# A change to a kernel

A Trainium2 kernel in raw Bass. Each change is traced through the code before it is run; then its result is given, and at the end why.

## The inputs

From the reference program:

~~~python
D_MODEL = 2048
BATCH = 1
SEQ = 512
DEPTH = 1
CTX_LEN = 256
GRID_W = 64
EPS = 1e-6
MIX_W = D_MODEL
HY_W = D_MODEL // 4
MLA_HEADS = 8
MLA_DN = 128
MLA_DR = 64
MLA_DV = 128
MLA_W = MLA_HEADS * MLA_DV
Q_RANK = D_MODEL // 4
KV_RANK = D_MODEL // 8
POOL_W = D_MODEL // 4
POOL_WINDOWS = (2, 4, 8, 16)
N_POOL_GROUPS = len(POOL_WINDOWS)
POOL_GROUP = POOL_W // N_POOL_GROUPS
SHORT_CONV = 3
FILTER_EMB = 33
FILTER_BANDS = (FILTER_EMB - 1) // 2
FILTER_HIDDEN = 64
DECAY_TARGET = 1e-2
FAST_DECAY = 0.3
SLOW_DECAY = 1.5
ROPE_BASE = 10000.0
Q_BLOCK = 128
ATTN_SCALE = (MLA_DN + MLA_DR) ** -0.5
OFF_HY = 0
OFF_HY_G = OFF_HY + 3 * HY_W
OFF_Q = OFF_HY_G + HY_W
OFF_KV = OFF_Q + Q_RANK
OFF_KR = OFF_KV + KV_RANK
OFF_MLA_G = OFF_KR + MLA_DR
OFF_POOL = OFF_MLA_G + MLA_W
OFF_POOL_G = OFF_POOL + POOL_W
N_IN = OFF_POOL_G + POOL_W
kernel_name = "hybrid_hyena_mla_pool_prefix_dit"
~~~

The reference program's inputs, by name, type and shape:

~~~text
x: float32 [1, 512, 2048]
c: float32 [1, 2048]
ctx: float32 [1, 256, 2048]
c_ctx: float32 [2048]
norm_g: float32 [1, 2048]
w_ada: float32 [1, 2048, 6144]
b_ada: float32 [1, 6144]
w_in: float32 [1, 2048, 4928]
hy_conv_w: float32 [1, 3, 1536]
hy_conv_b: float32 [1, 1536]
hf_w1: float32 [1, 33, 64]
hf_b1: float32 [1, 64]
hf_freq: float32 [1, 64]
hf_w2: float32 [1, 64, 64]
hf_b2: float32 [1, 64]
hf_w3: float32 [1, 64, 2048]
hy_bias: float32 [1, 2, 512]
q_norm_g: float32 [1, 512]
w_uq: float32 [1, 512, 1536]
kv_norm_g: float32 [1, 256]
w_ukv: float32 [1, 256, 2048]
w_pool: float32 [1, 4, 128, 128]
pool_scale: float32 [1, 512]
w_out: float32 [1, 2048, 2048]
final_norm_g: float32 [2048]
~~~

## The kernel

This version passes the check below. Parts that the changes do not touch are left out, as marked.

~~~python
import math
from contextlib import ExitStack
import numpy as np
import concourse.bass as bass
from concourse import mybir
F32 = mybir.dt.float32
F32R = mybir.dt.float32r
ALU = mybir.AluOpType
ACT = mybir.ActivationFunctionType
AX = mybir.AxisListType
P = 128
D = 2048
KT = D // P
L = 512
LC = 256
LK = L + LC
EPS = 1e-6
HEADS, DN, DR, DV = 8, 128, 64, 128
SCALE = (DN + DR) ** -0.5
HF = L // 2
P_BSH, P_BSC, P_NG = 0, 16, 32
P_CW, P_CB, P_HB, P_QG, P_KG, P_PS = 48, 84, 96, 104, 108, 110
N_PAR = 114
T_POOL, T_Q = 13, 17
U_KV = 21 * L
U_COLS = U_KV + 3 * LK
A_TILES = 5
B_GROUPS = 17
CH = 4
KW = 3
TF, TC = (4, 20), (9, 25)
NEIGHBOURS = (2, 2, 8, 8, 10, 10, 18, 19, 26, 26, 30, 34)
GATES = 39
INVERSE, UNTURNED = (6, 9), (7, 10)
X_STEPS = (0, 2, 4, 5, 7, 8, 9, 10)
EARLY, LATE = 2, 12
def block_of(k):
    return k + (k >= LATE)
def shifts_of(k):
    return (k + 1 if k >= LATE else LATE - 1 + k if k < EARLY else k - 1)
MAGIC = 1.5 * 2.0 ** 23
TWO_PI = (6.28125, 0.0019340515136719, 1.2556659e-06)
PI_MAX = 3.1415925
def backbone(nc, mem, t, out):
    U, UG, at = mem["U"], mem["UG"], mem["at"]
    ident, ones, eps = mem["ident"], mem["ones"], mem["eps"]
    with ExitStack() as ctx:
        def alloc(name, cols, dt=F32):
            return ctx.enter_context(nc.sbuf_tensor(name, [P, cols], dt))
        def sem(name):
            return ctx.enter_context(nc.semaphore(name))
        first_in, silu_c = alloc("first_in", 2 * KT + 131 + N_PAR + 2), alloc("silu_c", 2 * KT)
        cond, hf = first_in[:, 0:2 * KT], first_in[:, 2 * KT:2 * KT + 131]
        par, comb = first_in[:, 2 * KT + 131:2 * KT + 131 + N_PAR], first_in[:, 2 * KT + 131 + N_PAR:]
        mod, scale_bias = alloc("mod", 4 * KT), alloc("scale_bias", KT)
        nrm, small, shift_cols = alloc("nrm", 8), alloc("hy_small", 8), alloc("shift_cols", 8)
        psum = ctx.enter_context(nc.psum_tensor("pp", [P, 8, 512], F32))
        ps = [psum[:, i, :] for i in range(8)]
        AW = A_TILES * P
        FREE = 43.75
        h_hi, h_lo = at("h_hi", FREE, KT * L, F32R), at("h_lo", FREE + 16, KT * L, F32R)
        wb_hi = at("w_hi", FREE + 32, 2 * 1024, F32R)
        wb_raw, wb_lo = at("w_raw", FREE + 36, KW * 1024), at("w_lo", FREE + 36, KW * 1024, F32R)
        TAB, TMP = FREE + 42, FREE + 54
        c_in_place, tmp, rstd, rstd_c = at("c_raw", TAB, KT * LC), at("h_tmp", TAB + 8, 2 * LK), at("rstd", TAB + 11, L), at("rstd_c", TMP, LC)
        a_hi, a_lo = at("a_hi", FREE + 14, 2 * L, F32R), at("a_lo", FREE + 30, 2 * L, F32R)
        spread = at("silu_spread", FREE + 13, 32 * KT)
        shift_x, shift_c = at("shift_x", TMP + 0.5, AW), at("shift_c", TMP + 1.75, 3 * P)
        rows = at("mod_rows", TMP + 2.5, 256)
        ada = [at(f"ada_raw{s}", p, 4096) for s, p in enumerate((16, 24, FREE + 32))]
        wa_raw_ = at("wa_raw", 32, 2 * AW)
        wa_first = at("wa_first", FREE + 25, EARLY * AW)
        c_hi, c_lo = at("hc_hi", 34.5, 2 * LC, F32R), at("hc_lo", 35.5, 2 * LC, F32R)
        wa_hi, wa_lo = at("wa_hi", 36.5, 2 * AW, F32R), at("wa_lo", 39, 2 * AW, F32R)
        fwd_hi, fwd_raw, fwd_lo = at("fwd_hi", TAB, 1536, F32R), at("fwd_raw", TAB + 4, 1536), at("fwd_lo", TAB + 4, 1536, F32R)
        inv_hi, inv_raw, inv_lo = at("inv_hi", TAB + 3, L, F32R), at("inv_raw", TAB + 7, L), at("inv_lo", TAB + 7, L, F32R)
        by_time = [at(f"y_by_time{x}", p, L) for x, p in enumerate((TAB + 8, TAB + 10))]
        last_hi, last_raw, last_lo = at("last_hi", 42.75, 256, F32R), at("last_raw", 43.25, 256), at("last_lo", 43.25, 256, F32R)
        T = at("temps", TMP, 5 * L)
        K = at("spectrum", 8, 8 * L)
        Z = at("z_spec", 24, 4 * L)
        h2 = at("filter_hidden", 28, L, F32R)
        steps_ = at("filter_steps", FREE, 4 * L)
        feats, arg, turns = steps_[0:33, 0:L], steps_[0:64, L:2 * L], steps_[0:64, 3 * L:4 * L]
        sines = (steps_[0:64, 2 * L:3 * L], at("filter_sine", 42.75, L)[0:64, :])
        tap_hi, tap_lo = at("tap_hi", 29, 4 * L, F32R), at("tap_lo", 33, 4 * L, F32R)
        g_hi, g_lo = at("g_hi", 29, 4 * L, F32R), at("g_lo", 33, 4 * L, F32R)
        w3_raw, w3_lo, w3_hi = at("w3_raw", 0, 2 * L), at("w3_lo", 0, 2 * L, F32R), at("w3_hi", 2, 2 * L, F32R)
        zt_hi, zt_lo = at("zt_hi", 0, 2 * L, F32R), at("zt_lo", 2, 2 * L, F32R)
        gate_raw, gate_acc = at("w_gate_raw", TAB, 4096), at("gate_acc", TAB + 8, 2048)
        gate_hi, gate_lo = at("gate_hi", TAB, 2048, F32R), at("gate_lo", TAB + 8, 2048, F32R)
        head_raw, wh_lo_, wh_hi_ = at("wh_raw", FREE, 2560), at("wh_lo", FREE + 5, 2560, F32R), at("wh_hi", FREE + 16, 2560, F32R)
        q_hi, q_lo = at("q_hi", FREE + 10, 2 * L, F32R), at("q_lo", FREE + 12, 2 * L, F32R)
        qr = at("q_rope", FREE + 14, 2 * L, F32R)
        k_hi, k_lo = at("k_hi", FREE + 21, 2 * LK, F32R), at("k_lo", FREE + 24, 2 * LK, F32R)
        v_hi, v_lo = at("v_hi", FREE + 27, 6 * 256, F32R), at("v_lo", FREE + 30, 6 * 256, F32R)
        pt_hi, pt_lo = at("pt_hi", FREE + 33, 6 * L, F32R), at("pt_lo", TAB + 10, 6 * L, F32R)
        qn_hi, qn_lo = at("qn_hi", TAB, 4 * L, F32R), at("qn_lo", 16 + T_Q, 4 * L, F32R)
        kv_hi, kv_lo = at("kv_hi", TAB + 4, 2 * LK, F32R), at("kv_lo", 37, 2 * LK, F32R)
        kr_hi, kr_lo = at("kr_hi", TAB + 7, LK, F32R), (at("kr_lo0", 40, LK, F32R), at("kr_lo1", TAB + 8.5, LK, F32R))
        wp, edge, st = at("w_pool", TMP + 4, 4 * P), at("edge", 24.75, 64), at("softmax_stats", 24.875, 16)
        m_lo = at("m_lo", 0, KT * L, F32R)
        m_hi = [at(f"m_hi{k}", p, L, F32R) for k, p in enumerate(
            [TAB + i for i in range(7)] + [FREE + 39, FREE + 40, FREE + 41, FREE + 20, FREE + 9] + [16 + T_Q + i for i in range(4)])]
        wo_places = (FREE, FREE + 5, FREE + 10)
        wo_raw = [at(f"wo_raw{i}", p, 2048) for i, p in enumerate(wo_places)]
        wo_low_ = [at(f"wo_lo{i}", p, 2048, F32R) for i, p in enumerate(wo_places)]
        wo_high_ = [at("wo_hi0", 19, 2048, F32R), at("wo_hi1", FREE + 16, 2048, F32R)]
        gate_rows_, gain, y_out = at("gate_rows", 25, D), at("gain", TAB + 10, D), at("y", FREE + 21, 4 * D)
        out_tmp, ss, rs = at("out_tmp", TAB + 14, L), at("row_sums", TAB + 15, 16), at("row_scale", TAB + 15.25, 12)
        def x_tile(k):
            return UG[:, bass.ts(k, L)]
        def c_tile(k):
            return c_in_place[:, bass.ts(k, LC)]
        def wa_raw(j):
            return (wa_first if j < EARLY else wa_raw_)[:, (j % 2) * AW:(j % 2 + 1) * AW]
        def lane(x, s, n=1024, pitch=1024):
            return x[:, s * pitch:s * pitch + n]
        def tmp_of(i):
# ... lines 120 to 192 left out
        ada_in = [sem(f"ada_in{s}") for s in range(3)]
# ... lines 194 to 198 left out
        c_in = [sem(f"c_in{i}") for i in range(2)]
        csq, csum_done, row_sums, a_scaled = sem("ctx_sq"), sem("ctx_sum"), sem("weight_row_sums"), sem("a_scaled")
        a_hi_done, a_lo_done = sem("a_hi_done"), sem("a_lo_done")
        root_done = sem("root_done")
        ada_mm, rows_done, comb_mm = sem("ada_mm"), sem("rows_done"), sem("comb_mm")
        mod_done, mod_scale, first_x_in, scaled = sem("mod_done"), sem("mod_scale"), sem("first_x_in"), sem("scaled")
        h_hi_done, h_lo_done = sem("h_hi_done"), sem("h_lo_done")
        wa_hi_done, wa_lo_done = sem("wa_hi_done"), sem("wa_lo_done")
        mmA_done, evA_done = sem("mmA_done"), sem("evA_done")
        wb_hi_done, wb_lo_done = sem("wb_hi_done"), sem("wb_lo_done")
        ev_done, mmc_done, tile_mm = sem("ev_done"), sem("mmc_done"), sem("tile_mm")
        tab_in, hf_in, feat_in, w3_in = sem("tab_in"), sem("half_in"), sem("feat_in"), sem("w3_in")
        dec_in = [sem(f"decay_in{s}") for s in range(2)]
        fixed_hi, fixed_lo = sem("fixed_hi"), sem("fixed_lo")
        mlp_mm, mlp_arg, mlp_sin = sem("mlp_mm"), sem("mlp_arg"), sem("mlp_sin")
        conv_done, centre_done = sem("conv_done"), sem("centre_done")
        taps_mm, taps_mul, taps_sum, taps_hi, taps_sq, taps_lo = (sem(n) for n in (
            "taps_mm", "taps_mul", "taps_sum", "taps_hi", "taps_sq", "taps_lo"))
        sq_sum, norm_mm, norm_root, norm_done = sem("sq_sum"), sem("norm_mm"), sem("norm_root"), sem("norm_done")
        spec_mm, k_even, k_done = sem("spec_mm"), sem("k_even"), sem("k_done")
        tr_done, zt_hi_done, zt_lo_done = sem("tr_done"), sem("zt_hi_done"), sem("zt_lo_done")
        f_mm, f_odd, f_done = sem("f_mm"), sem("f_odd"), sem("f_done")
        mirror_done, g_sum, g_hi_done, g_lo_done = (sem(n) for n in (
            "mirror_done", "g_sum", "g_hi_done", "g_lo_done"))
        by_time_done = sem("by_time_done")
        i_mm, bias_done, y_done = sem("i_mm"), sem("bias_done"), sem("y_done")
        step, pool_step = sem("dve_step_p"), sem("pool_step_p")
        rope_in, wq_in, wk_in, wv_in = sem("rope_in"), sem("query_w_in"), sem("key_w_in"), sem("value_w_in")
        nsq_done, nsum_done, sum_mm = sem("norm_sq_done"), sem("norm_sum_done"), sem("norm_sum_mm")
        swap_in, gate_cut = sem("swap_in"), sem("gate_cut")
        kr_done, kr_cut = sem("kr_done"), sem("kr_cut")
        nrm_done, nrm_hi, nrm_lo = sem("nrm_done_a"), sem("nrm_hi"), sem("nrm_lo")
        wh_hi, wh_lo = sem("wh_hi_done"), sem("wh_lo_done")
        q_mm, q_hi_done, q_lo_done = sem("q_mm"), sem("q_hi_done"), sem("q_lo_done")
        k_mm, k_hi_done, k_lo_done = sem("key_mm"), sem("k_hi_done"), sem("k_lo_done")
        v_mm, v_hi_done, v_lo_done = sem("v_mm"), sem("v_hi_done"), sem("v_lo_done")
        r_mm, qr_copy, qr_sin, qr_rot = (sem(n) for n in ("r_mm", "qr_copy", "qr_sin", "qr_rot"))
        qr_hi, qr_lo = sem("qr_hi"), sem("qr_lo")
        s_mm, max_done, e_done, p_done = sem("s_mm"), sem("max_done"), sem("e_done"), sem("p_done")
        t_mm, pt_hi_done, pt_lo_done, pv_mm, o_done = sem("t_mm"), sem("pt_hi_done"), sem("pt_lo_done"), sem("pv_mm"), sem("o_done")
        pool_done, pool_mm, pool_out = sem("pool_done"), sem("pool_mm"), sem("pool_out")
        rope_step, st_max, st_rec = sem("dve_step_a"), sem("st_max"), sem("st_rec")
        xr_in = sem("x_rows_and_gain_in")
        wo_in = [sem(f"wo_in{s}") for s in range(3)]
        mix_hi, mix_lo, gate_out = sem("mix_hi"), sem("mix_lo"), sem("gate_out")
        wo_hi, wo_lo, wo_mm, mm_done = sem("wo_hi_done"), sem("wo_lo_done"), sem("wo_mm"), sem("wo_bank_mm")
        oscaled, res_done, osq_done, fin_done, stored = (sem("out_scaled"), sem("y_done_o"), sem("sq_done_o"),
                                                                     sem("fin_done"), sem("stored"))
        wo_gated, row_sum, row_scale, gained, fin_act = sem("wo_gated"), sem("row_sum"), sem("row_scale_done"), sem("gained"), sem("fin_act")
        def out_chunk_done(eng, n):
            if n % 4 == 3:
                eng.wait_ge(mm_done, n + 1)
            else:
                eng.wait_ge(wo_mm, 3 * (n // 4) + n % 4 + 1)
        def x_there(eng, k):
            if k == 0:
                eng.wait_ge(first_x_in, 16)
            else:
                eng.wait_ge(x_in[k // 2 % 4], 16 * (k // 8) + 16)
        def c_there(eng, k):
            eng.wait_ge(c_in[k // 2 % 2], 16 * (k // 4) + 16)
        def chunk_done(eng, n):
            if n % 4 == 3:
                eng.wait_ge(tile_mm, 2 * (n // 4) + 2)
            else:
                eng.wait_ge(mmc_done, 3 * (n // 4) + n % 4 + 1)
        block = ctx.enter_context(nc.Block())
        @block.sync
        def _(eng):
            eng.dma_start(first_in[:], t["first"]).then_inc(cond_in, 16)
            def load_x(p):
                if p >= 4:
                    eng.wait_ge(sq_done, 2 * p - 6)
                a = p * 1024 if p else L
                eng.dma_start(UG[:, a:(p + 1) * 1024], t["xT"][:, a:(p + 1) * 1024]).then_inc(x_in[p % 4], 16)
            def load_c(p):
                if p >= 2:
                    eng.wait_ge(csq, 2 * p - 2)
                eng.dma_start(c_in_place[:, p * L:(p + 1) * L], t["cT"][:, p * L:(p + 1) * L]).then_inc(c_in[p % 2], 16)
            def load_ada(b):
                if b >= 3:
                    eng.wait_ge(ada_mm, b - 2)
                dst, src = (ada[b % 3][:, 0:2048], t["w_scale"][b]) if b < EARLY else (ada[b % 3][:], t["w_ada"][b - EARLY])
                eng.dma_start(dst, src).then_inc(ada_in[b % 3], 16)
            def load_wa(j):
                if j >= 2:
                    eng.wait_ge(wa_lo_done, j - 1)
                if j >= EARLY + 2:
                    eng.wait_ge(row_sums, shifts_of(j - 2))
                eng.dma_start(wa_raw(j)[:, 0:AW - DR], t["wa"][j, :, :]).then_inc(wa_in[j % 2], 16)
            eng.dma_start(ada[0][:, 0:1024], t["w_scale"][0, :, 0:1024]).then_inc(ada_in[0], 16)
            eng.dma_start(ada[0][:, 1024:2048], t["w_scale"][0, :, 1024:2048]).then_inc(hf_in, 16)
            load_wa(0)
            eng.dma_start(UG[:, 0:L], t["xT"][:, 0:L]).then_inc(first_x_in, 16)
            load_c(0)
            load_ada(1)
            load_x(0)
            load_wa(1)
            for j in range(2, KT):
                if j == LATE:
                    load_ada(LATE)
                load_ada(block_of(j))
                if j % 2 == 0:
                    load_c(j // 2)
                load_wa(j)
                if j in X_STEPS:
                    load_x(X_STEPS.index(j))
            def swap_rows(dst, src):
                eng.dma_start(dst[0::2, :], src[1::2, :]).then_inc(swap_in, 16)
                eng.dma_start(dst[1::2, :], src[0::2, :]).then_inc(swap_in, 16)
            def swap_queries(p):
                eng.wait_ge(qr_copy, p + 1)
                if p:
                    eng.wait_ge(qr_sin, p)
                swap_rows(q_swapped[:], ta)
            def load_b(n):
                if n >= KW:
                    chunk_done(eng, n - KW)
                eng.dma_start(lane(wb_raw, n % KW), t["wb"][n, :, :]).then_inc(wb_in[n % KW], 16)
            def load_decay(e):
                eng.dma_start(decay(e), t["decay"][e % 5, :, :]).then_inc(dec_in[e % 2], 16)
            def load_w3(o):
                eng.dma_start(w3_raw[:], t["w3"][o, :, :]).then_inc(w3_in, 16)
            eng.wait_ge(ada_mm, KT - 1)
            for n in range(KW):
                load_b(n)
            load_decay(0)
            load_decay(1)
            eng.wait_ge(scaled, 4)
            load_w3(0)
            eng.wait_ge(a_lo_done, 2 * KT)
            eng.wait_ge(csum_done, KT)
            eng.dma_start(fwd_raw[:], t["tables"][:, 0:1536]).then_inc(tab_in, 16)
            for n in range(KW, 4 * B_GROUPS):
                load_b(n)
                slot = n - 2
                if slot == 1:
                    eng.wait_ge(mlp_sin, 4)
                    eng.dma_start(last_raw[:], t["tables"][:, 2048:2304]).then_inc(tab_in, 16)
                if slot == 10:
                    eng.wait_ge(h_lo_done, KT)
                    eng.wait_ge(fixed_hi, 2)
                    eng.dma_start(inv_raw[:], t["tables"][:, 1536:2048]).then_inc(tab_in, 16)
                for o in range(2):
                    for l in range(1, 4):
                        if slot == TF[o] + l:
                            eng.wait_ge(taps_mul, 4 * o + l)
                            load_decay(5 * o + l + 1)
                if slot == TC[0] + 4:
                    eng.wait_ge(f_mm, 4)
                    load_w3(1)
                if slot == TC[0] + 9:
                    eng.wait_ge(g_sum, 8)
                    load_decay(5)
                    load_decay(6)
                if slot == 40:
                    eng.wait_ge(y_done, 12)
                    for dst, name in ((rope_c, "rope_c"), (rope_s, "rope_s"), (wp[:], "w_pool"), (edge[:], "edge")):
                        eng.dma_start(dst, t[name]).then_inc(rope_in, 16)
                k = slot - GATES + 1
                if 0 <= k < KT:
                    if k >= 2:
                        eng.wait_ge(row_sums, KT + k - 1)
                    elif k == 0:
                        eng.wait_ge(i_mm, 16)
                    eng.dma_start(gate_raw[:, (k % 2) * 2048:(k % 2 + 1) * 2048], t["w_gate"][k, :, :]).then_inc(gate_in[k % 2], 16)
                if slot == 46:
# ... lines 366 to 496 left out
        def _(eng):
# ... lines 498 to 520 left out
            def token_root(r):
                eng.wait_ge(sum_mm, r + 1)
                eng.activation(tmp[:, r * LC:(r + 1) * LC], ps[7][:, 256:512], ACT.Sqrt, bias=eps[:, 0:1], scale=1.0 / D).then_inc(root_done, 1)
# ... lines 524 to 530 left out
            def rows_out(b):
                eng.wait_ge(ada_mm, b + 1)
                a = P if b < EARLY else 0
# ... lines 534 to 537 left out
            def modulation(j):
# ... lines 539 to 543 left out
                if j >= EARLY:
                    shift_of(j, 0)
            def late_shifts():
                eng.wait_ge(comb_mm, LATE + 1)
                for k in range(EARLY):
# ... lines 549 to 570 left out
            for j in range(KT - 1):
# ... lines 572 to 596 left out
                if j + 2 == LATE:
                    rows_out(LATE)
# ... lines 599 to 712 left out
            def context_root():
                eng.wait_ge(sum_mm, 4)
                eng.activation(prob(1)[:, 0:L], ps[4][:], ACT.Sqrt, bias=eps[:, 0:1], scale=1.0 / 256)
                eng.activation(prob(1)[:, L:LK], ps[5][:, 0:LC], ACT.Sqrt, bias=eps[:, 0:1], scale=1.0 / 256).then_inc(root_done, 1)
# ... lines 717 to 722 left out
            def query_root():
                eng.wait_ge(sum_mm, 5)
                eng.activation(tb, ps[4][:], ACT.Sqrt, bias=eps[:, 0:1], scale=1.0 / 512).then_inc(root_done, 1)
# ... lines 726 to 818 left out
            eng.activation(shift_cols[:], ps[7][:, 256:264], ACT.Copy).then_inc(root_done, 1)
            tokens(6)
            tokens(7)
            eng.wait_ge(root_done, 3)
# ... lines 823 to 825 left out
            for n in range(4 * B_GROUPS):
# ... lines 827 to 830 left out
                if n == 0:
                    eng.activation(tmp[:, L:LK], ps[7][:, 0:256], ACT.Sqrt, bias=eps[:, 0:1], scale=1.0 / D).then_inc(root_done, 1)
# ... lines 833 to 966 left out
            for tok in range(4):
# ... lines 968 to 970 left out
                eng.activation(rs[:, 3 * tok + 1:3 * tok + 2], ss[:, 4 * tok + 3:4 * tok + 4], ACT.Sqrt, bias=rs[:, 3 * tok:3 * tok + 1],
                               scale=1.0 / D).then_inc(root_done, 1)
# ... lines 973 to 982 left out
        def _(eng):
# ... lines 984 to 1006 left out
            def shifted(j):
# ... lines 1008 to 1010 left out
                if j == EARLY:
                    eng.memset(shift_x[:, AW - DR:AW], 0.0)
                    eng.memset(shift_c[:, 3 * P - DR:3 * P], 0.0)
                for dst, x, sh in ((shift_x[:, 0:AW - DR], w[:, 0:AW - DR], mod[:, 4 * j:4 * j + 1]),
                                   (shift_c[:, 0:3 * P - DR], w[:, 2 * P:AW - DR], mod[:, 4 * j + 1:4 * j + 2])):
                    if j == EARLY:
                        ins = eng.tensor_scalar(dst, x, sh, None, ALU.mult)
                    else:
                        eng.wait_ge(row_sums, shifts_of(j) - 1)
                        ins = eng.scalar_tensor_tensor(out=dst, in0=x, scalar=sh, in1=dst, op0=ALU.mult, op1=ALU.add)
# ... lines 1021 to 1037 left out
            def token_reciprocal(r):
                eng.wait_ge(root_done, r + 1)
# ... lines 1040 to 1055 left out
            def context_factor():
                eng.wait_ge(root_done, 4)
# ... lines 1058 to 1081 left out
            for j in range(KT - 1):
# ... lines 1083 to 1086 left out
                if j + 1 >= EARLY:
# ... lines 1088 to 1108 left out
                if j + 2 == LATE:
                    for k in range(EARLY):
# ... lines 1111 to 1131 left out
            def neighbour_taps(i):
                src, dst = conv_raw(i), conv_out(i)
                eng.wait_ge(centre_done, i + 1)
                link(eng.scalar_tensor_tensor(out=dst[:, 1:L], in0=src[:, 0:L - 1], scalar=par[:, P_CW + i:P_CW + i + 1],
                                              in1=dst[:, 1:L], op0=ALU.mult, op1=ALU.add))
                eng.scalar_tensor_tensor(out=dst[:, 0:L - 1], in0=src[:, 1:L], scalar=par[:, P_CW + 24 + i:P_CW + 25 + i],
                                         in1=dst[:, 0:L - 1], op0=ALU.mult, op1=ALU.add).then_inc(conv_done, 1)
# ... lines 1139 to 1256 left out
            def context_reciprocal(part):
                eng.wait_ge(root_done, 5)
# ... lines 1259 to 1399 left out
            for n in range(4 * B_GROUPS):
# ... lines 1401 to 1505 left out
                if n in (59, 60):
                    eng.wait_ge(root_done, 6)
# ... lines 1508 to 1545 left out
                if n >= 2 and n != 29:
                    low(n - 2)
                if i == 2 and p:
                    gate(2 * p - 1)
                if i == 6:
                    if p < 3:
                        keys(2 * p + 2, 1)
                    gate(2 * p)
                if n == 29:
                    pooled(0)
                if 27 <= n < 31:
                    mixed(n - 27)
                if p == 4:
                    continue
                if i == 0 and p:
                    keys(2 * p + 1, 0)
                if i == 1:
                    keys(2 * p + 1, 1)
                    rope_low(2 * p + 1)
                if i == 2:
                    value_tiles(p, 0)
                if i == 3:
                    value_tiles(p, 1)
                    value_tiles(p, 2)
                if p == 3:
                    continue
                if i == (1 if p else 2):
                    query_weights(p + 1)
                if i == (2 if p else 3):
                    key_weights(p + 1)
                if i == 4:
                    rope_cos(p + 1)
                    keys(2 * p + 2, 0)
                if i == 5:
                    rope_sin(p + 1)
                    queries(2 * p + 2)
                    value_weights(p + 1)
                if i == 6:
                    rope_low(2 * p + 2)
                if i == 7:
                    queries(2 * p + 3)
            wo_low(1)
            for k in range(4, 8):
                mixed(k)
            gate(7)
            wo_low(2)
            for k in range(8, 16):
                mixed(k)
            wo_low(3)
            eng.wait_ge(gate_out, 1)
            eng.wait_ge(xr_in, 80)
            for n in range(4, 16):
                wo_low(n)
                if 11 <= n < 15:
                    gate_into(n + 1)
                if n % 4 == 1 and n > 4:
                    for tok in range(4):
                        residual(n // 4 - 1, tok)
            for tok in range(4):
                r = rs[:, 3 * tok:3 * tok + 1]
                eng.wait_ge(osq_done, 9 + tok)
                link(eng.tensor_reduce(r, ss[:, 4 * tok:4 * tok + 3], AX.X, ALU.add))
                eng.tensor_scalar(r, r, 1.0 / D, EPS, ALU.mult, ALU.add).then_inc(row_sum, 1)
            for tok in range(4):
                residual(3, tok)
                r = rs[:, 3 * tok:3 * tok + 3]
                eng.wait_ge(root_done, tok + 7)
                eng.reciprocal(r[:, 2:3], r[:, 1:2]).then_inc(row_scale, 1)
                eng.wait_ge(row_scale, tok + 1)
                eng.wait_ge(gained, 9 + tok)
                mid, end = y_out[:, tok * D + 1024:tok * D + 1536], y_out[:, tok * D + 1536:(tok + 1) * D]
                eng.tensor_scalar(mid, mid, r[:, 2:3], None, ALU.mult).then_inc(fin_done, 1)
                eng.scalar_tensor_tensor(out=end, in0=end, scalar=r[:, 2:3], in1=gain[:, 1536:D], op0=ALU.mult, op1=ALU.mult).then_inc(fin_done, 1)
        @block.tensor
        def _(eng):
            def at_work(n):
                for _ in range(n):
                    eng.matmul(ps[5][:, 0:P], ones[:], ones[:], start=True, stop=True)
            def ada_vectors(b):
                if b:
                    eng.wait_ge(mod_scale, b - (b > LATE))
                if b > EARLY:
                    eng.wait_ge(mod_done, b - EARLY + (EARLY - 1) * (b > LATE))
                eng.wait_ge(ada_in[b % 3], 16 * (b // 3) + 16)
                n = P if b < EARLY else 256
                for kk in range(KT):
                    if b == 0 and kk == 8:
                        at_work(1)
                        eng.wait_ge(hf_in, 16)
                    strip = kk % 4
                    mm = eng.matmul(ps[7][32 * strip:32 * strip + 32, 256 - n:256], spread[:, 32 * kk:32 * kk + 32],
                                    ada[b % 3][:, kk * n:(kk + 1) * n], start=kk < 4, stop=kk >= KT - 4,
                                    tile_position=(0, 32 * strip))
                mm.then_inc(ada_mm, 1)
            def combine(b):
                eng.wait_ge(rows_done, b + 1)
                if b >= EARLY:
                    eng.matmul(ps[7][:, 0:2], rows[:, 0:P], comb[:], start=True, stop=True)
                eng.matmul(ps[7][:, 2:4], rows[:, P:2 * P], comb[:], start=True, stop=True).then_inc(comb_mm, 1)
            def tile(i, j):
                first, last, s = j == 0, j == KT - 1, j % 2
                hh, hl = a_hi[:, s * L:(s + 1) * L], a_lo[:, s * L:(s + 1) * L]
                ch, cl = lane(c_hi, s, LC, LC), lane(c_lo, s, LC, LC)
                a, b = (lane(w, s, AW, AW)[:, i * P:(i + 1) * P] for w in (wa_hi, wa_lo))
                if i == 4:
                    xs, cs = ((a, hh), (a, hl)), ((a, ch), (a, cl))
                else:
                    xs = ((a, hh), (b, hh), (a, hl)) if first else ((a, hh), (a, hl), (b, hh))
                    cs = ((a, ch), (a, cl), (b, ch))
                for n, (w, x) in enumerate(xs):
                    if first and i == 0 and n:
                        eng.wait_ge(*((a_lo_done, 1) if n == 2 else (wa_lo_done, 1)))
                    mm = eng.matmul(ps[i][:], w, x, start=first and n == 0, stop=last and n == len(xs) - 1)
                if i >= 2:
                    if j == 0 and i == 2:
                        eng.wait_ge(a_lo_done, 2)
                    o = ps[5 + (i - 2) // 2][:, (i % 2) * LC:(i % 2 + 1) * LC]
                    for n, (w, x) in enumerate(cs):
                        mm = eng.matmul(o, w, x, start=first and n == 0 and i != 3, stop=last and n == len(cs) - 1, skip_group_check=True)
                return mm
            def square_sums(r):
                eng.wait_ge(sum_done, KT)
                eng.matmul(ps[7][:, 256:512], ones[:], rstd[:, r * LC:(r + 1) * LC], start=True, stop=True).then_inc(sum_mm, 1)
            def shift_columns():
                eng.wait_ge(row_sums, KT)
                eng.wait_ge(csum_done, KT)
                eng.wait_ge(root_done, 2)
                for i in range(8):
                    w = shift_x[:, i * P:(i + 1) * P] if i < 5 else shift_c[:, (i - 5) * P:(i - 4) * P]
                    eng.matmul(ps[7][:, 256 + i:257 + i], w, ones[:, 0:1], start=True, stop=True)
                eng.matmul(ps[7][:, 0:256], ones[:], rstd_c[:], start=True, stop=True).then_inc(sum_mm, 1)
            def hidden(layer):
                if layer == 0:
                    eng.wait_ge(cond_in, 16)
                    eng.wait_ge(feat_in, 16)
                    eng.matmul(ps[6][0:64, :], hf[0:33, 0:64], feats, start=True, stop=True).then_inc(mlp_mm, 1)
                else:
                    eng.wait_ge(mlp_sin, 1)
                    eng.matmul(ps[6][0:64, :], hf[0:64, 64:128], sines[0], start=True, stop=True).then_inc(mlp_mm, 1)
            eng.wait_ge(const, 1)
            at_work(4)
            hidden(0)
            eng.wait_ge(silu_done, 2)
            ada_vectors(0)
            at_work(2)
            combine(0)
            at_work(4)
            for j in range(KT):
                if j:
                    eng.wait_ge(wa_lo_done, j + 1)
                    eng.wait_ge(a_lo_done, 2 * j + 1)
                else:
                    eng.wait_ge(wa_hi_done, 1)
                    eng.wait_ge(a_hi_done, 1)
                if j == 1:
                    eng.wait_ge(ident_in, 16)
                for i in range(A_TILES):
                    if i == 2 and j:
                        eng.wait_ge(a_lo_done, 2 * j + 2)
                    if j == 0 and i == 4:
                        eng.wait_ge(mlp_arg, 3)
                    mm = tile(i, j)
                    if j == 0 and i == 1:
                        combine(1)
                        hidden(1)
                    if i == 0 and j + 1 < KT:
                        if j in (11, 12):
                            eng.wait_ge(root_done, j - 10)
                        ada_vectors(block_of(j + 1))
                    if j + 2 == LATE and i == 3:
                        eng.wait_ge(root_done, 1)
                        ada_vectors(LATE)
                    if i == 1 and 0 < j < KT - 1:
                        combine(block_of(j + 1))
                    if j + 2 == LATE and i == 4:
                        combine(LATE)
                    if i == 1 and j in (10, 11):
                        square_sums(j - 10)
                    if j == KT - 1 and i < 2:
                        mm.then_inc(mmA_done, 1)
                        if i == 1:
                            shift_columns()
                mm.then_inc(mmA_done, 1)
            def products(n, k, i):
                kk = (n % CH) * CH + k
                hh, hl = h_hi[:, kk * L:(kk + 1) * L], h_lo[:, kk * L:(kk + 1) * L]
                o, ol = (n % 2) * 1024 + k * 256 + i * P, (n % KW) * 1024 + k * 256 + i * P
                a, b = wb_hi[:, o:o + P], wb_lo[:, ol:ol + P]
                for m, (w, x) in enumerate(((a, hh), (a, hl), (b, hh))):
                    mm = eng.matmul(ps[i][:], w, x, start=(kk == 0 and m == 0), stop=(kk == KT - 1 and m == 2))
                return mm
            def half_chunk(n, part):
                c, g = n % CH, n // CH
                if part == 0:
                    eng.wait_ge(wb_lo_done, n + 1)
                    if g == 0:
                        eng.wait_ge(h_lo_done, 4 * c + 4)
                if c == 0:
                    if g:
                        eng.wait_ge(ev_done, 2 * g - 1 + part)
                    else:
                        eng.wait_ge(evA_done, 1 + part)
                if c in (0, 3):
                    for k in range(CH):
                        mm = products(n, k, part)
                    if c == 3:
                        mm.then_inc(tile_mm, 1)
                else:
                    for k in (2 * part, 2 * part + 1):
                        for i in range(2):
                            mm = products(n, k, i)
                if c < 3 and part:
                    mm.then_inc(mmc_done, 1)
            def passes(dst, ws, xs, first, last):
                for m, (w, x) in enumerate(((ws[0], xs[0]), (ws[0], xs[1]), (ws[1], xs[0]))):
                    mm = eng.matmul(dst, w, x, start=first and m == 0, stop=last and m == 2)
                return mm
            def taps(o, l):
                n = 4 * o + l
                eng.wait_ge(fixed_lo, 4 if o else 1)
                eng.wait_ge(mlp_sin, 4)
                if n:
                    eng.wait_ge(taps_mul, n)
                    if l == 0:
                        eng.wait_ge(by_time_done, 4)
                else:
                    eng.wait_ge(evA_done, 5)
                    eng.wait_ge(root_done, 4)
                for d in range(2):
                    w = h2[:, l * P:(l + 1) * P]
                    eng.matmul(ps[6 + d][:], w, w3_hi[:, d * L:(d + 1) * L], start=True, stop=False)
                    mm = eng.matmul(ps[6 + d][:], w, w3_lo[:, d * L:(d + 1) * L], start=False, stop=True)
                mm.then_inc(taps_mm, 1)
            def spectrum(o, l):
                n = 4 * o + l
                pr, jt, r = l // 2, l % 2, n % 2
                eng.wait_ge(taps_lo, n + 1)
                eng.wait_ge(fixed_lo, 2)
                if l == 0 and o:
                    eng.wait_ge(y_done, 4)
                for x in (1, 0):
                    if l == 2:
                        eng.wait_ge(*((k_even, o + 1) if x else (k_done, 5 * o + 1)))
                    b = (2 * r + x) * L
                    for ft in range(2 if pr else 1):
                        a = forward_columns(x, pr, jt) + ft * P
                        bank = 2 + 2 * x + ft if pr else 2 + 2 * jt + x
                        mm = passes(ps[bank][:], (fwd_hi[:, a:a + P], fwd_lo[:, a:a + P]),
                                    (tap_hi[:, b:b + L], tap_lo[:, b:b + L]), jt == 0 or not pr, jt == 1 or not pr)
                mm.then_inc(spec_mm, 1)
            def norms(o):
                eng.wait_ge(sq_sum, 4 * o + 4)
                eng.wait_ge(taps_mul, 4 * o + 4)
                for c in range(4):
# ... lines 1800 to 1808 left out
            def transposes(n):
# ... lines 1810 to 1818 left out
                for b in range(2):
                    for jt in range(2):
                        for cc in range(2):
                            src = u(2 * half + cc)[:, b + 2 * jt::4]
                            mm = eng.transpose(ps[6 + b][:, jt * 256 + cc * P:jt * 256 + (cc + 1) * P], src, ident[:])
# ... lines 1824 to 1956 left out
            def scores(n):
# ... lines 1958 to 1970 left out
                for half in range(2):
                    dst = psum[:, 2 * s + half, 0:384]
                    passes(dst, both(q_hi, q_lo, hh * L + qt * P, P), both(k_hi, k_lo, hh * LK + half * 384, 384), True, False)
                    eng.matmul(dst, rope, kr_hi[:, half * 384:(half + 1) * 384], start=False, stop=False)
                    mm = eng.matmul(dst, rope, kr_lo[hh][:, half * 384:(half + 1) * 384], start=False, stop=True)
# ... lines 1976 to 2004 left out
            def out_part(b, c, tok):
# ... lines 2006 to 2008 left out
                for k in range(4):
                    kk = 4 * c + k
                    if b == 0 and (tok == 0 or c == 0):
                        eng.wait_ge(mix_lo, kk + 1)
                    x, w = kk * L + tok * P, k * L
                    for m, (a, v) in enumerate(((m_hi[kk][:, tok * P:(tok + 1) * P], hi), (m_hi[kk][:, tok * P:(tok + 1) * P], lo), (m_lo[:, x:x + P], hi))):
                        mm = eng.matmul(psum[:, 4 * (b % 2) + tok, :], a, v[:, w:w + L],
                                        start=(kk == 0 and m == 0), stop=(kk == 15 and m == 2))
# ... lines 2017 to 2101 left out
def layout(inputs):
# ... lines 2103 to 2123 left out
    blocks = np.concatenate([ss[:, :, EARLY:LATE], late, ss[:, :, LATE:]], axis=2)
# ... lines 2125 to 2162 left out
    return {
# ... lines 2164 to 2178 left out
        "w_scale": np.ascontiguousarray(ss[:, :, :EARLY, 1].transpose(2, 1, 0, 3)).reshape(EARLY, P, 2048),
        "w_ada": np.ascontiguousarray(blocks.transpose(2, 1, 0, 3, 4)).reshape(KT - EARLY + 1, P, 4096),
# ... lines 2181 to 2195 left out
~~~

## The check

Each version is built for the chip and then run in the instruction-level simulator with its race detector on. The run must end, and the outputs must be finite and agree with the reference within bounds. A version can fail by a data race, a semaphore race, a deadlock, NaN or inf, wrong values, a read of memory that it has not written, or a refusal by the build. The simulator fills memory that was never written with NaN and refuses most reads of bytes that still belong to an earlier tile.

## Change 1, to the kernel above

~~~diff
--- before.py
+++ after.py
@@ -279,7 +279,11 @@
                 if b >= 3:
                     eng.wait_ge(ada_mm, b - 2)
                 dst, src = (ada[b % 3][:, 0:2048], t["w_scale"][b]) if b < EARLY else (ada[b % 3][:], t["w_ada"][b - EARLY])
-                eng.dma_start(dst, src).then_inc(ada_in[b % 3], 16)
+                if b < EARLY:
+                    eng.dma_start(dst, src).then_inc(ada_in[b % 3], 16)
+                else:
+                    eng.dma_start(dst[:, 0:2048], src[:, 0:2048]).then_inc(ada_in[b % 3], 16)
+                    eng.dma_start(dst[:, 2048:4096], src[:, 2048:4096]).then_inc(ada_in[b % 3], 16)
             def load_wa(j):
                 if j >= 2:
                     eng.wait_ge(wa_lo_done, j - 1)
@@ -1626,9 +1630,12 @@
                     eng.wait_ge(mod_scale, b - (b > LATE))
                 if b > EARLY:
                     eng.wait_ge(mod_done, b - EARLY + (EARLY - 1) * (b > LATE))
-                eng.wait_ge(ada_in[b % 3], 16 * (b // 3) + 16)
+                first_half = 32 * (b // 3) + 16 - (16 if b % 3 < EARLY and b >= 3 else 0)
+                eng.wait_ge(ada_in[b % 3], first_half)
                 n = P if b < EARLY else 256
                 for kk in range(KT):
+                    if b >= EARLY and kk == 8:
+                        eng.wait_ge(ada_in[b % 3], first_half + 16)
                     if b == 0 and kk == 8:
                         at_work(1)
                         eng.wait_ge(hf_in, 16)
~~~

### Trace

1. The diff, in order.
   - Hunk 1, `load_ada(b)`: for `b >= EARLY` (2), the single 4096-column DMA becomes two DMAs of 2048 columns. Both go into slot `ada[b % 3]`, and both add 16 to the same `ada_in[b % 3]`. For b of 0 and 1 the form is unchanged.
   - Hunk 2, `ada_vectors(b)`: the wait value becomes `first_half`, and a second wait for `first_half + 16` is placed before `kk == 8` for `b >= EARLY`.

2. Are the two slices legal and complete? `ada` tiles have 4096 columns. `w_ada` is shaped `(KT - EARLY + 1, P, 4096)`, so `src` is [128, 4096] and each half is [128, 2048]. Both lie in bounds and together cover the old transfer. Source and destination run fp32 to fp32 as before. This closes.

3. Does the column split match the loop? For `b >= EARLY`, n = 256, so kk = 7 reads columns 1792:2048 and kk = 8 reads 2048:2304. The second wait stands exactly at the boundary. This closes.

4. Do the totals agree?
   - Slot 0: b = 0 adds 16 through the direct `ada[0][:, 0:1024]` load, while its other half goes to `hf_in`. b = 3 gives first_half = 32 + 16 - 16 = 32, and the counter goes 16, 32, 48. b = 6 gives 64 and 80; b = 9 gives 96 and 112; b = 12 gives 128 and 144; b = 15 gives 160 and 176.
   - Slot 1: b = 1 is one DMA, to 16. b = 4 waits for 32 then 48. b = 16 waits for 160 + 16 - 16 = 160, then 176.
   - Slot 2: b = 2 waits for 16 then 32. b = 5 waits for 48 then 64. b = 14 waits for 144 then 160.
   
   Every final value equals the sum of the increments issued, so no wait is out of reach and there is no deadlock from the arithmetic.

5. Could halves of different blocks be in flight on one counter? `load_ada(b)` for b >= 3 first runs `eng.wait_ge(ada_mm, b - 2)`, which needs block b - 3 to have finished its matmuls. Those matmuls include the second-half wait, so the slot's older DMAs have fully landed. The LATE block keeps sequence too: the sync queue issues 11, 12, 13, and the tensor queue consumes 11 at `j = 10, i = 0`, 12 at `i = 3`, and 13 at `j = 11`. Cross-block reuse closes.

6. Could the two halves of one block be confused? At b = 2 slot 2 starts from 0. The sync queue issues `dst[:, 0:2048]` and directly after it `dst[:, 2048:4096]`, with no wait between, both with `.then_inc(ada_in[2], 16)`. TensorE then waits for `ada_in[2] >= 16` and reads columns 0:2048. Both transfers can be outstanding at that wait.
   The Trainium skill, in its DMA page, says a DMA's 16 arrives as separate increments from up to 16 engines that finish independently. It also says that with two DMAs in flight on one semaphore an intermediate count can be met by the later DMA's early completions. With 128 partitions k is 16, so for example ten increments from the first half and six from the second make 16 while six engines' share of the first half is still missing. Two DMAs on one queue are not ordered in completion.
   So the wait for 16 does not identify the first half. The matmuls at kk = 0..7 may read columns that a DMA is still writing.

7. Does any other printed wait order the first half? Before `kk = 0` stand `mod_scale`, `mod_done` and the `ada_in` wait. The first two order earlier modulation work, not this load. Nothing else depends on the first half's arrival. The second wait, for 32, is sound, since it needs both full increments, but it comes after eight matmuls have already read. The finding stands, and it repeats at every b from 2 to 16: for instance b = 3 at 32 over a base of 16, and b = 14 at 144 over a base of 128.

8. How does the neighbouring code split a load? The two halves of block 0 use `ada_in[0]` and `hf_in`, separate counters, with `hf_in` waited at kk = 8. That form identifies each half; the added form does not.

9. Other places: the matmul flags, `tile_position` strips and the `ada_mm` increment are unchanged, so a wait in mid-group leaves PSUM accumulation as it was. The `at_work(1)` branch still runs only for b = 0.

10. Weighing. Shapes, totals and slot reuse hold. The intermediate wait over two unordered DMAs sharing one semaphore is first met at b = 2, and is present in the structure whatever the timing. The underlying stale read is possible on some schedules, but the ambiguous wait itself is there on all of them. The forecast is a semaphore race on `ada_in`, ahead of any data race or wrong value that would follow from it.

Verdict before the run: it fails with a semaphore race (chance of passing: 7 in 100).

### Result

The version failed with a semaphore race.

~~~text
SemaphoreRace: PE (I-4069) waits for semaphore $109 ada_in2 >= 16, which can be met by SP (I-181) (incremented it to 16) and also by SP (I-182) (incremented it to 32): on hardware the wait may pass after either.
~~~

## Trying a fix

Step 6 found this fault: SP (I-181) and SP (I-182) are the two halves of block 2, and PE (I-4069) is its wait for `ada_in2 >= 16`. The repair can count second halves apart in every slot; step 8's `hf_in`, `first_x_in` and `cond_in` can serve without new semaphores.

~~~diff
--- before.py
+++ after.py
@@ -284,5 +284,7 @@
                 else:
                     eng.dma_start(dst[:, 0:2048], src[:, 0:2048]).then_inc(ada_in[b % 3], 16)
-                    eng.dma_start(dst[:, 2048:4096], src[:, 2048:4096]).then_inc(ada_in[b % 3], 16)
+                    if b == EARLY:
+                        eng.wait_ge(cond_in, 16)
+                    eng.dma_start(dst[:, 2048:4096], src[:, 2048:4096]).then_inc((hf_in, first_x_in, cond_in)[b % 3], 16)
             def load_wa(j):
                 if j >= 2:
@@ -1631,10 +1633,9 @@
                 if b > EARLY:
                     eng.wait_ge(mod_done, b - EARLY + (EARLY - 1) * (b > LATE))
-                first_half = 32 * (b // 3) + 16 - (16 if b % 3 < EARLY and b >= 3 else 0)
-                eng.wait_ge(ada_in[b % 3], first_half)
+                eng.wait_ge(ada_in[b % 3], 16 * (b // 3) + 16)
                 n = P if b < EARLY else 256
                 for kk in range(KT):
                     if b >= EARLY and kk == 8:
-                        eng.wait_ge(ada_in[b % 3], first_half + 16)
+                        eng.wait_ge((hf_in, first_x_in, cond_in)[b % 3], 16 * (b // 3) + (32 if b % 3 == 2 else 16))
                     if b == 0 and kk == 8:
                         at_work(1)
~~~

Each half now has its own counter. `hf_in` and `first_x_in` hold 16 before blocks 3 and 4, so their second halves bring 32; `cond_in` holds 16 before block 2, which brings 32. The added SP wait and the `ada_mm` waits order reuse after the earlier counts. The risk is a left-out use of `cond_in` or `first_x_in` expecting another total, likely absent. No semaphore is added, which matters because the message's number $109 and the long list after it suggest little room. Chance of passing: 86 in 100.

The patched version passed the check.

The run confirms that no wait can now be met by either of a block's two halves and that the reused counters pass; it was not run on a chip. The patch cures the fault and keeps the split. At b = 2 SP now waits for `cond_in` before it issues the second half and all later loads. That `ada_mm >= 2` puts block 4's increment after the first load on `first_x_in` rests partly on left-out lines.

## Why change 1 failed

The rule comes from the message and from the Trainium skill's DMA page: engines finish independently, so two DMAs in flight on one semaphore can fill a count together. A wait at an intermediate count is sound only when the second increment is ordered after that wait or after the increments it counts. Before the change each block had one DMA on its `ada_in` counter (block 0's other half went to `hf_in`), and the next load of its slot waited on `ada_mm`, so only one increment could meet each count. By the same page a chip could read stale weights; not run.

The trace in hindsight. Step 6 decided it. Recounted, the values in step 4 hold (slot 0: 32/48, 64/80, 96/112, 128/144, 160/176; slot 2: 16/32, 48/64, 144/160), as do the bases 16 and 128 in step 7. The `mod_done` wait that step 7 lists stands only for `b > EARLY`, so not at b = 2; nothing turns on it. The result settles that the b = 2 wait is ambiguous; the repeats at later b are not named by the message and follow from the code alone. The patched version separates the halves in all three slots and passes, and the run shows no second fault.

To carry over. When one DMA is split in two on the same semaphore and a new wait sits at the intermediate count, check whether the second DMA's increment is ordered after that wait or after the first DMA's increments; if it is ordered after neither, the count does not identify the first half.
